# A change to a kernel

A Trainium2 kernel in raw Bass. Each change is traced through the code before it is run; then its result is given, and at the end why.

## The inputs

From the reference program:

~~~python
D_MODEL = 2048
BATCH = 1
SEQ = 256
DEPTH = 1
DEC_BATCH = 8
DEC_SEQ = 8
PAST_LEN = 2048
PAGE_SIZE = 128
N_META = 16
MIX_WIDTH = D_MODEL
GLA_WIDTH = MIX_WIDTH // 2
GLA_HEADS = 4
GLA_DV = GLA_WIDTH // GLA_HEADS
GLA_DK = GLA_DV // 2
GLA_KEY_WIDTH = GLA_HEADS * GLA_DK
GLA_RANK = 16
GLA_GATE_NORM = 16.0
GLA_CHUNK = 64
S5_WIDTH = MIX_WIDTH - GLA_WIDTH
S5_GROUP = 16
S5_GROUPS = S5_WIDTH // S5_GROUP
S5_STATE = 64
N_GROUPS = 4
EXPERTS_PER_GROUP = 8
N_EXPERTS = N_GROUPS * EXPERTS_PER_GROUP
EXPERT_HIDDEN = D_MODEL // 4
TOP_K = 2
EXPERT_BLOCK = 128
EPS = 1e-6
IN_COLS = 2 * GLA_KEY_WIDTH + 2 * GLA_WIDTH + GLA_RANK + S5_WIDTH
kernel_name = 'hymba_gla_s5_hmoe_step'
~~~

The reference program's inputs, by name, type and shape:

~~~text
x_prompt: float32 [1, 256, 2048]
x_sample: float32 [8, 8, 2048]
state_gla: float32 [1, 8, 4, 128, 256]
state_s5_re: float32 [1, 8, 64, 64]
state_s5_im: float32 [1, 8, 64, 64]
meta: float32 [16, 2048]
g_mix: float32 [1, 2048]
w_in: float32 [1, 2048, 4112]
w_gk2: float32 [1, 16, 512]
b_gk: float32 [1, 512]
g_gla: float32 [1, 4, 256]
lam_re: float32 [1, 64, 64]
lam_im: float32 [1, 64, 64]
log_dt: float32 [1, 64]
s5_b_re: float32 [1, 64, 64, 16]
s5_b_im: float32 [1, 64, 64, 16]
s5_c_re: float32 [1, 64, 16, 64]
s5_c_im: float32 [1, 64, 16, 64]
d_skip: float32 [1, 64, 16]
w_glu: float32 [1, 1024, 1024]
b_glu: float32 [1, 1024]
w_out: float32 [1, 2048, 2048]
g_ffn: float32 [1, 2048]
w_rg: float32 [1, 2048, 4]
b_rg: float32 [1, 4]
w_re: float32 [1, 4, 2048, 8]
b_re: float32 [1, 4, 8]
w_gate: float32 [1, 32, 2048, 512]
w_up: float32 [1, 32, 2048, 512]
w_down: float32 [1, 32, 512, 2048]
g_final: float32 [2048]
~~~

## The kernel

This version passes the check below. Parts that the changes do not touch are left out, as marked.

~~~python
import math
from contextlib import ExitStack
import concourse.bass as bass
from concourse import mybir
F32 = mybir.dt.float32
I32 = mybir.dt.int32
U32 = mybir.dt.uint32
BF16 = mybir.dt.bfloat16
ALU = mybir.AluOpType
ACT = mybir.ActivationFunctionType
AX = mybir.AxisListType
D = 2048
KT = D // 128
N_META, SEQ, NSEQ, DSEQ = 16, 256, 8, 8
NPRE = N_META + SEQ
NS = NSEQ * DSEQ
T = NPRE + NS
TO = SEQ + NS
XT_ROWS = T // 3
XW = 256
H, DK, DV = 4, 128, 256
RANK = 16
G, P, GC = 64, 64, 16
NJ = G * P // 128
LC = 4
NCK, NPC, NCO, MC = T // LC, NPRE // LC, TO // LC, N_META // LC
NB = NJ // 4
CL = 32
NCP = (NPRE + CL - 1) // CL
PADT = NCP * CL - NPRE
NCS = NS // CL
NCH = NCP + NCS
SPC = CL // DSEQ
NG, EPG, NE, HID = 4, 8, 32, 512
CAP = 32
EPR = 4
SLOTS = EPR * CAP
NA = 2 * TO
NOVF = (NA - 1) // (CAP + 1)
NROUND = NE // EPR
GPAD = 8
NL = GPAD + NE
NOP = (NOVF + EPR - 1) // EPR
EPS = 1e-6
OFF_Q, OFF_K, OFF_V, OFF_R, OFF_A, OFF_U = 0, 512, 1024, 2048, 3072, 3088
MAGIC = 1.5 * 2.0 ** 23
# ... lines 47 to 49 left out
BIG = 3.0e38
NO_ROW = 4096
ARENA = 53188
TILES = ([("u", c) for c in range(8)] + [("a", 0)] + [("q", h) for h in range(4)] + [("k", h) for h in range(4)]
         + [("v", m) for m in range(8)] + [("r", m) for m in range(2)] + [("gk", h) for h in range(4)]
         + [("r", m) for m in range(2, 8)] + [("glu", c) for c in range(8)])
TIDX = {t: i for i, t in enumerate(TILES)}
CHUNKS = ([("u", i) for i in range(4)] + [("q", i) for i in range(2)] + [("k", i) for i in range(2)]
          + [("v", i) for i in range(4)] + [("r", i) for i in range(4)] + [("glu", i) for i in range(4)]
          + [("out", i) for i in range(8)])
CIDX = {c: i for i, c in enumerate(CHUNKS)}
COL0 = {"u": OFF_U, "q": OFF_Q, "k": OFF_K, "v": OFF_V, "r": OFF_R}
GLA_FRONT = [2 * TIDX[("r", 5)] + c for c in range(6)] + [2 * TIDX[("glu", c)] for c in range(5)]
GLA_BACK = [f + 1 for f in GLA_FRONT]
STATE_TILE, C_TILE = 1, 2
S5_TURN = [12 + 5 * c for c in range(NB)]
S5_IN = [h + 2 for h in S5_TURN]
S5_KEEP = [h + 4 for h in S5_TURN]
S5_OUT = [h + 6 for h in S5_TURN]
class Steps:
    def __init__(self, eng, sem):
        self.eng, self.sem, self.n = eng, sem, 0
    def __call__(self, ins):
        ins.then_inc(self.sem, 1)
        self.n += 1
    def sync(self):
        if self.n:
            self.eng.wait_ge(self.sem, self.n)
class Region:
    def __init__(self, arena, start, size):
        self.arena, self.at, self.end = arena, start, start + size
    def take(self, *shape, parts=128):
        n = int(math.prod(shape))
        a = self.arena[0:parts, self.at:self.at + n]
        self.at += n
        assert self.at <= self.end, (self.at, self.end)
        if len(shape) == 1:
            return a
        names = "abcd"[:len(shape)]
        return a.rearrange(f"p ({' '.join(names)}) -> p {' '.join(names)}", **dict(zip(names[1:], shape[1:])))
def bc(ap, axis, n):
    shape = list(ap.shape)
    assert shape[axis] == 1
    shape[axis] = n
    return ap.broadcast_to(shape)
def build(nc, A):
    ctx = ExitStack()
    with ctx:
        def sem(name):
            return ctx.enter_context(nc.semaphore(name))
        arena = ctx.enter_context(nc.sbuf_tensor("arena", [128, ARENA], F32))
        ps = ctx.enter_context(nc.psum_tensor("ps", [128, 8, 512], F32))
        SIZE_A, SIZE_B, SIZE_C, SIZE_D = 24576, 8192, 5120, 12288
# ... lines 103 to 108 left out
        E = r.take(2, 4, NCK)
        BW = [r.take(2, 4, 128) for _ in range(2)]
        CA = [r.take(2, 4, 128) for _ in range(2)]
# ... lines 112 to 115 left out
        xnT = ra.take(KT, T)
        at_u = ra.at
        U4 = ra.take(NB, 4, NCK)
        qT = ra.take(NCH, H, CL)
        kT = ra.take(NCH, H, CL)
        at_v = ra.at
        vT = ra.take(2, NCH, H * CL)
        rT = ra.take(8, TO)
        aT = ra.take(T)
        at_g = ra.at
        bG = ra.take(NCH, H, CL)
# ... lines 127 to 141 left out
        o_all = Region(arena, at_u, 2688).take(NCH - 1, DV)
# ... lines 143 to 164 left out
        HT = r.take(4, CAP)
# ... lines 166 to 190 left out
        eb = r.take(NCH, H, CL)
        en = r.take(NCH, H, CL)
        at_z = r.at
        zT = r.take(8, TO)
        at_S = r.at
        S = r.take(H, DV)
        BP = r.take(2, NJ, 32)
        CT = r.take(2, 8, 128)
# ... lines 199 to 215 left out
        ident = r.take(128)
# ... lines 217 to 222 left out
        ggla, bgk, bglu = r.take(8), r.take(H), r.take(8)
# ... lines 224 to 229 left out
        KT_ = r.take(128)
# ... lines 231 to 301 left out
        proj_read = sem("proj_read")
# ... lines 303 to 322 left out
        st_added = sem("st_added")
        o_sqrt = sem("o_sqrt")
        o_rstd = sem("o_rstd")
        o_scaled = sem("o_scaled")
        o_turned = sem("o_turned")
        mix_gla = sem("mix_gla")
# ... lines 329 to 332 left out
        hl_copied = sem("hl_copied")
# ... lines 334 to 387 left out
        CB = (2, 3, 5, 6)
        WB = (5, 6)
        YB = (4, 7)
        XB = (2, 3, 5, 6)
        OB = ((0, 1, 4), (5, 6, 4))
        FB = (5, 7)
        TR = [128, 128, 64]
        BU = (2, 3)
        (LR, LI, LDT, DT, X, TH, N_, R_, T1, T2, CARG, MAG, SI, CO, ABR, ABI, DEN, RDEN, FR, FI) = range(20)
        def pr(i):
            return prm[:, i, :]
        par = prm[:, 20, 8:10]
        def st_count(c):
            return 2 * min(c, NCP) + 2 * SPC * max(c - NCP, 0)
        def state_bank(c, s_, h_):
            if c == 0:
                return (2, 3, 6, FB[0])[h_], 0
            return ((2, 3), FB)[s_ % 2][h_ % 2], DV * (h_ // 2)
        hn_rows = nc.dram_tensor("hn_rows", (TO, D), F32, kind="Internal").ap()
        def gate_up(i):
            return ps[:, 1, 256 * (i % 2):256 * (i % 2) + 256].rearrange("p (k x t) -> p k x t", k=4, x=2)
        block = ctx.enter_context(nc.Block())
        def chunk_view(ap):
            return ap.rearrange("p h i -> p (h i)")
        @block.sync
        def _(sp):
# ... lines 414 to 433 left out
            def load_rows(dst, src, t):
                for b in range(2):
                    d_, s_ = (v.rearrange("r (a b w) -> r a b w", b=2, w=XW)[:, :, b] for v in (dst, src))
                    sp.dma_start(d_, s_).then_inc(x_loaded[t], 16)
# ... lines 438 to 476 left out
            def expert_weights(e, first, pieces, fine=False):
                step = 1 if fine else 2
                for j in pieces[::step]:
# ... lines 480 to 488 left out
                    sp.dma_start(arena[:, 2048 * j:2048 * (j + step)],
                                 src[bass.ds(e, 1), :, 2048 * at:2048 * (at + step)].rearrange("e p n -> (e p) n"))\
                        .then_inc(piece_loaded[j], 16)
            sp.wait_ge(st_added, 2 * st_count(NCH))
            sp.dma_start(A["new_gla_prompt"][0, 0].rearrange("h k v -> k h v"), S).then_inc(s_stored, 16)
            for i in range(2):
                sp.dma_start(A["new_gla_sample"][0, SPC * i:SPC * i + SPC].rearrange("s h k v -> k s h v"), sstate[i])\
                    .then_inc(states_stored, 16)
            for i in range(2, 8):
                load_chunk(CIDX[("out", i)])
                if i == 2:
                    sp.wait_ge(mix_gla, 2 * (NCH - 1))
                    sp.wait_ge(states_stored, 32)
                if i < 5:
# ... lines 503 to 522 left out
        def _(pool):
            gp = nc.gpsimd
            st = Steps(pool, pool_steps)
            def keep(ap, pattern, base, mult, count=masks_made):
                st.sync()
                return gp.affine_select(out=ap, in_=ap, compare_op=ALU.is_ge, fill=0.0, base=base,
                                        pattern=pattern, channel_multiplier=mult)
            st(gp.memset(ident, 1.0))
            st(keep(ident, [[-1, 128]], 0, 1))
            st.sync()
            keep(ident, [[1, 128]], 0, -1).then_inc(ident_made, 1)
            def mul(o, a, b):
                st(gp.tensor_tensor(o, a, b, ALU.mult))
            def add(o, a, b):
                st(gp.tensor_tensor(o, a, b, ALU.add))
            def sub(o, a, b):
                st(gp.tensor_tensor(o, a, b, ALU.subtract))
# ... lines 540 to 594 left out
            st(keep(m8, [[-GC, 8]], 0, 1))
            st(keep(m8, [[GC, 8]], GC - 1, -1))
            st.sync()
            p4 = prm[:, 20, 10:14]
            m8v = m8.rearrange("p (a g) -> p a g", g=2)
            st(gp.tensor_tensor(p4.rearrange("p (a g) -> p a g", g=2), m8v[:, 0:2], m8v[:, 2:4], ALU.add))
            st.sync()
            st(gp.tensor_tensor(par, p4[:, 0:2], p4[:, 2:4], ALU.add))
            for m in (qT, kT):
                st(gp.memset(m[:, 0, :, 0:PADT], 0.0))
            st(gp.memset(BP, 0.0))
            st(gp.memset(wgk, 0.0))
            st(gp.memset(wa[:, :, RANK:], 0.0))
            for b in range(2):
                st(gp.memset(Gm[b], 0.0))
            st.sync()
            pool.sem_inc(masks_made, 1)
            pool.wait_ge(trig_ready, 4)
            ab_re, ab_im = AK[:, 0, 0], AK[:, 1, 0]
# ... lines 614 to 634 left out
            def cmul(o, a, e, w):
                t = [x[:, 0:NJ * w].rearrange("p (j w) -> p j w", w=w) for x in tw]
                er, ei = (bc(x.unsqueeze(2), 2, w) for x in e)
                st.sync()
                mul(t[0], a[0], er)
                mul(t[1], a[1], ei)
                mul(t[2], a[0], ei)
                mul(t[3], a[1], er)
                st.sync()
                sub(o[0], t[0], t[1])
                add(o[1], t[2], t[3])
            def cols(tab, a, b):
                return tab[:, 0, :, a:b], tab[:, 1, :, a:b]
            def power(k):
                return AK[:, 0, k - 1], AK[:, 1, k - 1]
            def thin(x):
                return tuple(v.unsqueeze(2) for v in x)
# ... lines 652 to 695 left out
            pool.wait_ge(wr_ready, 1)
            gp.tensor_tensor(Wr, Wr, bc(gT2.unsqueeze(2), 2, NL), ALU.mult).then_inc(wr_ready, 1)
            pool.wait_ge(hl_copied, 2)
            for r_, name in enumerate(("re", "im")):
                pool.dma_start(A[f"new_s5_{name}_prompt"].rearrange("l b (j g) p -> (l b j) (g p)", g=2),
                               hlT[0:NJ, 3 * r_, :]).then_inc(stores, 16)
                dst = A[f"new_s5_{name}_sample"].rearrange("l b (j g) p -> (l b j) (g p)", g=2)
                for m in range(2):
                    pool.dma_start(dst[128 * m:128 * m + 128, :], hlT[:, 3 * r_ + 1 + m, :]).then_inc(stores, 16)
            pool.wait_ge(st_added, 2 * st_count(NCH))
            pool.wait_ge(mix_s5, 8)
            pool.wait_ge(s_stored, 16)
# ... lines 708 to 786 left out
        def _(act):
# ... lines 788 to 794 left out
            def load_table(func):
                st.sync()
                st(sc.activation(warm, ident[0:1, 0:1], func))
# ... lines 798 to 804 left out
            def square(t):
                act.wait_ge(x_loaded[t], (64, 32, 64)[t])
                if t == 2:
                    act.wait_ge(xn_sq, 1)
                ejunk = arena[0:XT_ROWS, D * (t % 2):D * (t % 2) + D]
                sc.activation(ejunk, xr[:, t, :], ACT.Square, accum_out=xss[0:XT_ROWS, 0, t:t + 1]).then_inc(xn_sq, 1)
            def root(t):
                act.wait_ge(xn_rstd, 2 * t + 1)
                sc.activation(xss[0:XT_ROWS, 0, t:t + 1], xss[0:XT_ROWS, 0, t:t + 1], ACT.Sqrt).then_inc(xn_sqrt, 1)
            def part(n):
                t, g = n // 4, n % 4
                act.wait_ge(gmix_loaded, 16)
                act.wait_ge(xn_turned, n + 1)
                for k in range(4):
                    x = sc.activation(xnT[:, 4 * g + k, XT_ROWS * t:XT_ROWS * t + XT_ROWS],
                                      ps[:, XB[n % 4], XT_ROWS * k:XT_ROWS * k + XT_ROWS], ACT.Copy,
                                      scale=gmix[:, 4 * g + k:4 * g + k + 1])
                x.then_inc(xn_ready_act, 1)
# ... lines 823 to 825 left out
            act.wait_ge(xn_rstd, 6)
            sc.activation(xr[:, 2, :], xr[:, 2, :], ACT.Copy, scale=xss[0:XT_ROWS, 1, 2:3]).then_inc(xn_scaled[2], 1)
            load_table(ACT.Exp)
            act.wait_ge(arg_ready, 2)
            sc.activation(pr(MAG), pr(X), ACT.Exp).then_inc(trig_ready, 1)
            sc.activation(MAG4, pr(X), ACT.Exp, scale=float(LC)).then_inc(trig_ready, 1)
            part(9)
            part(11)
            sc.activation(pr(SI), pr(R_), ACT.Sin).then_inc(trig_ready, 1)
            sc.activation(pr(CO), pr(CARG), ACT.Sin).then_inc(trig_ready, 1)
            def copy_states():
                act.wait_ge(prm_turned, 2)
                sc.activation(dR, ps[:, 4, 5 * NJ:6 * NJ], ACT.Copy).then_inc(vec_ready, 1)
                sc.activation(vecs, ps[:, 4, 3 * NJ:3 * NJ + 20], ACT.Copy).then_inc(vec_ready, 1)
                sc.activation(gT2, ps[:, 4, 3 * NJ + 20:3 * NJ + 36], ACT.Copy).then_inc(vec_ready, 1)
                act.wait_ge(xn_turned, 12)
                sc.activation(h0.rearrange("p r b j -> p (r b j)"), ps[:, 7, :], ACT.Copy).then_inc(h0_ready, 1)
            def copy_c():
                for i in range(4):
                    act.wait_ge(pad_turned, i + 1)
                    out = CT[:, i // 2, 4 * (i % 2):4 * (i % 2) + 4, :].rearrange("p c x -> p (c x)")
                    sc.activation(out, ps[:, CB[i], :], ACT.Copy).then_inc(ct_ready, 1)
            def copy_weights(c):
                act.wait_ge(pad_turned, 4 + 2 * c + 1)
                if c >= 2:
                    act.wait_ge(bu_done, c - 1)
                for r_ in range(2):
                    sc.activation(BW[c % 2][:, r_].rearrange("p q s -> p (q s)"), ps[:, WB[r_], :], ACT.Copy)\
                      .then_inc(bt_ready, 1)
            def decay(c):
                if c == 0:
                    act.wait_ge(trig_ready, 4)
                    act.wait_ge(masks_made, 1)
                if c >= 2:
                    act.wait_ge(scanned, 2 * (c - 1))
                for q in range(4):
                    j = 4 * c + q
                    sc.activation(dec[c % 2][:, q], s5mask, ACT.Copy, scale=MAG4[:, j:j + 1]).then_inc(dec_ready, 1)
            def keep_last(c):
                act.wait_ge(rotated, 2 * (c + 1))
                act.wait_ge(h0_ready, 1)
                hp = Hp[c % 2]
                for r_ in range(2):
                    st(sc.activation(hl[:, r_, :, 4 * c:4 * c + 4].rearrange("p s q -> p q s"),
                                     hp[:, r_, :, NPC:NCK + 1:DSEQ // LC], ACT.Copy))
                st.sync()
                for r_ in range(2):
                    sc.activation(hp[:, r_, :, NPC:NCK:DSEQ // LC],
                                  h0[:, r_, :, 4 * c:4 * c + 4].rearrange("p s q -> p q s"), ACT.Copy).then_inc(hl_saved, 1)
            def read_y(c):
                act.wait_ge(h_used, c + 1)
                for q in range(4):
                    for i in range(LC):
                        at = zT[32 * q:32 * q + 32, c, i:TO:LC]
                        y = sc.activation(at, ps[32 * i:32 * i + 32, YB[c % 2], NCO * q:NCO * q + NCO], ACT.Copy)
                y.then_inc(y_read, 1)
            def evacuate(p):
                kind, i = TILES[p]
                act.wait_ge(proj_done, p + 1)
                src = ps[:, p % 2, 0:T]
                if kind == "u":
                    for q in range(4):
                        for t in range(LC):
                            u = sc.activation(U4[32 * t:32 * t + 32, i, q, :], ps[32 * q:32 * q + 32, p % 2, t:T:LC], ACT.Copy)
                    u.then_inc(proj_read, 1)
                elif kind == "a":
                    act.wait_ge(xn_turned, 12)
                    sc.activation(aT, src, ACT.Copy).then_inc(proj_read, 1)
                elif kind in "qkv":
                    if kind == "v" and i == 0:
                        act.wait_ge(xn_turned, 12)
                    if kind == "v":
                        h_, dst = i // 2, vT[:, i % 2].rearrange("p c (h i) -> p c h i", i=CL)
                    else:
                        h_, dst = i, qT if kind == "q" else kT
                    scale = DK ** -0.5 if kind == "q" else 1.0
                    st(sc.activation(dst[:, 0, h_, PADT:CL], src[:, 0:N_META], ACT.Copy, scale=scale))
                    sc.activation(dst[:, 1:, h_, :], src[:, N_META:].rearrange("p (c i) -> p c i", i=CL), ACT.Copy,
                                  scale=scale).then_inc(proj_read, 1)
                elif kind == "gk":
                    act.wait_ge(scanned, 2 * NB)
                    act.wait_ge(hl_saved, 2 * NB)
                    act.wait_ge(vec_ready, 2)
                    st(sc.activation(bG[:, 0, i, PADT:CL], src[:, 0:N_META], ACT.Identity, bias=bgk[:, i:i + 1]))
                    sc.activation(bG[:, 1:, i, :], src[:, N_META:].rearrange("p (c i) -> p c i", i=CL), ACT.Identity,
                                  bias=bgk[:, i:i + 1]).then_inc(proj_read, 1)
                elif kind == "r":
                    sc.activation(rT[:, i, :], src[:, 0:TO], ACT.Silu).then_inc(proj_read, 1)
                else:
                    if i >= 2:
                        act.wait_ge(mix_s5, i - 1)
                    sc.activation(glu_t[i % 2], src[:, 0:TO], ACT.Sigmoid, bias=bglu[:, i:i + 1]).then_inc(proj_read, 1)
            def gates():
                act.wait_ge(rotated, 2 * NB)
                act.wait_ge(proj_read, TIDX[("gk", 3)] + 1)
                act.wait_ge(gate_b, 1)
                flat = [x.rearrange("p c h i -> p (c h i)") for x in (bG, eb, en)]
                sc.activation(flat[2], flat[0], ACT.Abs).then_inc(gate_abs, 1)
                act.wait_ge(gate_abs, 1)
                sc.activation(flat[2], flat[2], ACT.Exp, scale=-1.0).then_inc(gate_abs, 1)
                act.wait_ge(gate_abs, 2)
                sc.activation(flat[2], flat[2], ACT.Ln, bias=1.0).then_inc(gate_abs, 1)
                act.wait_ge(gate_b, 3)
                sc.activation(flat[1], flat[0], ACT.Exp, scale=1.0 / 16).then_inc(gate_exp, 1)
                sc.activation(flat[2], flat[2], ACT.Exp, scale=-1.0 / 16).then_inc(gate_exp, 1)
                act.wait_ge(gate_b, 5)
                sc.activation(flat[0], flat[0], ACT.Exp, scale=1.0 / 16).then_inc(gate_exp, 1)
            def copy_v(c):
                act.wait_ge(front_done, c + 1)
                if c >= 2:
                    act.wait_ge(st_done, st_count(c - 1))
                sc.activation(Vn[c % 2], ps[:, 4, 0:DV], ACT.Copy).then_inc(v_copied, 1)
            def read_o(c):
                if c >= 1:
                    act.wait_ge(o_done, c)
                    st(sc.activation(junk, ps[:, 6, 0:DV], ACT.Square, accum_out=gss[:, c - 1:c]))
                    sc.activation(o_all[:, c - 1, :], ps[:, 6, 0:DV], ACT.Copy).then_inc(o_read, 1)
            def scale_o(chunks):
                for c in chunks:
                    sc.activation(o_all[:, c, :], o_all[:, c, :], ACT.Copy, scale=gss[:, 16 + c:17 + c]).then_inc(o_scaled, 1)
            for p in range(len(TILES)):
                if p == STATE_TILE:
# ... lines 948 to 964 left out
                    for c in range(NCH):
                        if GLA_BACK[c] == h_:
                            read_o(c)
                        if GLA_FRONT[c] == h_:
                            copy_v(c)
                if TILES[p] == ("glu", 5):
                    act.wait_ge(o_sqrt, 1)
                    sc.activation(gss[:, 0:NCH - 1], gss[:, 0:NCH - 1], ACT.Sqrt).then_inc(o_sqrt, 1)
                evacuate(p)
                if TILES[p] == ("glu", 6):
                    act.wait_ge(o_rstd, 1)
                    scale_o(range(5))
                if TILES[p] == ("glu", 7):
                    scale_o(range(5, NCH - 1))
                if TILES[p] == ("gk", 3):
                    gates()
            for i in range(2):
                act.wait_ge(hl_turned, i + 1)
                sc.activation(hlT[:, 3 * i:3 * i + 3, :], ps[:, 2 + i, 0:384].rearrange("p (a b) -> p a b", b=128),
                              ACT.Copy).then_inc(hl_copied, 1)
            load_table(ACT.Sqrt)
            for i in range(8):
                for t in range(3):
                    act.wait_ge(h_added, 3 * i + t + 1)
                    if 3 * i + t:
                        act.wait_ge(h_ss, 3 * i + t)
                    sc.activation(hjunk[0:TR[t]], hrow[0:TR[t], t, 256 * i:256 * i + 256], ACT.Square,
                                  accum_out=ssp[0:TR[t], t, i:i + 1]).then_inc(h_ss, 1)
                for k in range(2):
                    act.wait_ge(hn_turned, 2 * i + k + 1)
                    sc.activation(hT[i % 2][:, k, :], ps[:, 2 + k, 0:TO], ACT.Copy).then_inc(hnT_ready, 1)
            act.wait_ge(h_rstd, 1)
            sc.activation(hss[:, 0:3], hss[:, 0:3], ACT.Sqrt).then_inc(h_rstd, 1)
            act.wait_ge(logits_done, 1)
            sc.activation(logT[:, 1], ps[64:64 + NL, 7, 0:TO], ACT.Copy).then_inc(logitsT_ready, 1)
            act.wait_ge(h_rstd, 3)
            def scale_h(t):
                sc.activation(hn[0:TR[t], t, :], hrow[0:TR[t], t, :], ACT.Copy, scale=hss[0:TR[t], 4 + t:5 + t])\
                  .then_inc(hn_ready, 1)
# ... lines 1004 to 1010 left out
            def expert(m, i, inputs, last=False):
# ... lines 1012 to 1021 left out
                for x in range(2):
                    sc.activation(Os[CAP * i:CAP * i + CAP, 512 * x:512 * x + 512],
                                  ps[CAP * x:CAP * x + CAP, 6 + i % 2, :], ACT.Copy).then_inc(out_a, 1)
            load_table(ACT.Silu)
            expert(0, 0, 0)
# ... lines 1027 to 1043 left out
            def token_root(t):
                act.wait_ge(last_added, 2 * (t + 1))
                sc.activation(hn[0:TR[t], t, :], hrow[0:TR[t], t, :], ACT.Square, accum_out=ssum[0:TR[t], 8 + t:9 + t])\
                  .then_inc(fin_rstd[t], 1)
                act.wait_ge(fin_ss[t], 1)
                sc.activation(ssum[0:TR[t], 8 + t:9 + t], ssum[0:TR[t], 8 + t:9 + t], ACT.Sqrt).then_inc(fin_rstd[t], 1)
# ... lines 1050 to 1057 left out
            act.wait_ge(hsel_done, 1)
            sc.activation(hsel, ps[:, 6, :], ACT.Copy).then_inc(hsel_copied, 1)
            expert(m_last, 3, None, True)
            load_table(ACT.Sqrt)
# ... lines 1062 to 1067 left out
        def _(dve):
            ve = nc.vector
            st = Steps(dve, dve_steps)
            def mean(t):
                v = xss[0:XT_ROWS, 0, t:t + 1]
                dve.wait_ge(xn_sq, t + 1)
                ve.tensor_scalar(v, v, 1.0 / D, EPS, ALU.mult, ALU.add).then_inc(xn_rstd, 1)
            def inverse(t):
                dve.wait_ge(xn_sqrt, t + 1)
                ve.reciprocal(xss[0:XT_ROWS, 1, t:t + 1], xss[0:XT_ROWS, 0, t:t + 1]).then_inc(xn_rstd, 1)
            def scale(t):
                dve.wait_ge(xn_rstd, 2 * t + 2)
                ve.tensor_scalar(xr[:, t, :], xr[:, t, :], xss[0:XT_ROWS, 1, t:t + 1], None, ALU.mult).then_inc(xn_scaled[t], 1)
            def part(n):
                t, g = n // 4, n % 4
                dve.wait_ge(xn_turned, n + 1)
                ve.tensor_tensor(xnT[:, 4 * g:4 * g + 4, XT_ROWS * t:XT_ROWS * t + XT_ROWS],
                                 ps[:, XB[n % 4], 0:4 * XT_ROWS].rearrange("p (k t) -> p k t", k=4),
                                 bc(gmix[:, 4 * g:4 * g + 4].unsqueeze(2), 2, XT_ROWS), ALU.mult).then_inc(xn_ready, 1)
            dve.wait_ge(ldt_loaded, 16)
            ve.tensor_copy(ldt_x, bc(ldt_ld.unsqueeze(2), 2, P)).then_inc(ldt_spread, 1)
            for t in range(2):
                mean(t)
# ... lines 1091 to 1160 left out
            def copy_kernel(c):
                dve.wait_ge(pad_turned, 4 + 2 * c + 1)
                ve.tensor_copy(KT_, ps[:, YB[c % 2], TO:TO + 128]).then_inc(bu_read, 1)
# ... lines 1164 to 1223 left out
            def rotate_back(c):
                dve.wait_ge(scanned, 2 * (c + 1))
                if c >= 2:
                    dve.wait_ge(h_used, c - 1)
                st(ve.tensor_tensor(P1, cs, Gs, ALU.mult))
                st(ve.tensor_tensor(P2, sn, Gs, ALU.mult))
                st.sync()
                p1, p2 = (x.rearrange("p r (q m) -> p r q m", q=4) for x in (P1, P2))
                hp = Hp[c % 2]
                ve.tensor_tensor(hp[:, 0, :, 1:], p1[:, 0], p2[:, 1], ALU.subtract).then_inc(rotated, 1)
                ve.tensor_tensor(hp[:, 1, :, 1:], p1[:, 1], p2[:, 0], ALU.add).then_inc(rotated, 1)
# ... lines 1235 to 1239 left out
            for c in range(NB):
# ... lines 1241 to 1246 left out
                if c < NB - 1:
                    dve.wait_ge(rotated, 2 * (c + 1))
                    powers_c(c + 1)
                    tables(c + 1)
            def flat(x):
                return x.rearrange("p c h i -> p (c h i)")
            dve.wait_ge(proj_read, TIDX[("gk", 3)] + 1)
            ve.memset(bG[:, 0, :, 0:PADT], 0.0).then_inc(gate_b, 1)
            dve.wait_ge(gate_abs, 3)
            dve.wait_ge(gate_b, 1)
# ... lines 1257 to 1281 left out
            ve.tensor_tensor(bs, bc(lasts, 2, DSEQ), bs, ALU.subtract).then_inc(gate_b, 1)
            ve.tensor_tensor(flat(qT), flat(qT), flat(eb), ALU.mult).then_inc(gates_ready, 1)
            dve.wait_ge(gate_exp, 3)
            ve.tensor_tensor(flat(en), flat(en), flat(kT), ALU.mult).then_inc(gates_ready, 1)
            dve.wait_ge(gates_ready, 2)
            ve.tensor_tensor(flat(kT), flat(kT), flat(bG), ALU.mult).then_inc(gates_ready, 1)
            def front(c):
                f = FB[c % 2]
                sample = c >= NCP
                dve.wait_ge(front_done, c + 1)
                if c == 0:
                    dve.wait_ge(h_used, NB)
                if c >= 1:
                    dve.wait_ge(st_done, st_count(c))
                ve.tensor_tensor(PTm[c % 2], ps[:, f, 384:512], cmaskS if sample else cmaskP, ALU.mult)\
                  .then_inc(front_ready, 1)
                if sample:
                    qv = qT[:, c].unsqueeze(2)
                    for h_ in range(H):
                        st(ve.tensor_tensor(qexp[:, h_], bc(qT[:, c, h_:h_ + 1, :], 1, SPC), qmask, ALU.mult))
                    st.sync()
                if sample:
                    ve.tensor_tensor(Kexp, bc(ps[:, f, 256:384].unsqueeze(1), 1, SPC), bc(smask.unsqueeze(2), 2, 128), ALU.mult)\
                      .then_inc(front_ready, 1)
                else:
                    ve.tensor_copy(Kexp[:, 0], ps[:, f, 256:384]).then_inc(front_ready, 1)
            def add_states(c):
                sample = c >= NCP
                for s_ in range(SPC if sample else 1):
                    dve.wait_ge(st_done, st_count(c) + (4 * (s_ // 2) + 3 + s_ % 2 if sample else 2))
                    for h_ in range(H):
                        b_, at = state_bank(c, s_, h_)
                        if sample:
                            dst = sstate[c - NCP][:, s_, h_]
                            dcol = eb[:, c, h_, DSEQ * s_ + DSEQ - 1:DSEQ * s_ + DSEQ]
                        else:
                            dst, dcol = S[:, h_], eb[:, c, h_, CL - 1:CL]
                        if c == 0 and h_ == 0:
                            dve.wait_ge(masks_made, 3)
                        if h_ == 0 and c >= 1:
                            dve.wait_ge(st_added, 2 * st_count(c))
                        ve.scalar_tensor_tensor(out=dst, in0=dst, scalar=dcol, in1=ps[:, b_, at:at + DV], op0=ALU.mult,
                                                op1=ALU.add).then_inc(st_added, 1)
            def gate_s5(c):
                dve.wait_ge(proj_read, TIDX[("glu", c)] + 1)
                dve.wait_ge(z_ready, 1)
                ve.tensor_tensor(mixT[:, 8 + c, :], glu_t[c % 2], zT[:, c, :], ALU.mult).then_inc(mix_s5, 1)
            for c in range(NCH):
                front(c)
                add_states(c)
                kind, i = TILES[GLA_FRONT[c] // 2]
                if kind == "glu":
                    gate_s5(i)
            dve.wait_ge(o_read, NCH - 1)
            g10 = gss[:, 0:NCH - 1]
            ve.tensor_scalar(g10, g10, 1.0 / DV, EPS, ALU.mult, ALU.add).then_inc(o_sqrt, 1)
            gate_s5(5)
            dve.wait_ge(o_sqrt, 2)
            ve.reciprocal(gss[:, 16:16 + NCH - 1], g10).then_inc(o_rstd, 1)
            dve.wait_ge(proj_read, TIDX[("r", 7)] + 1)
            st(ve.tensor_tensor(rT, rT, bc(ggla.unsqueeze(2), 2, TO), ALU.mult))
            gate_s5(6)
            gate_s5(7)
            st.sync()
            for c in range(NCH - 1):
                for hf in range(2):
                    n = 2 * c + hf
                    dve.wait_ge(o_turned, n + 1)
                    dst = mixT[:, hf:8:2, CL * c:CL * c + CL]
                    ve.tensor_tensor(dst, ps[:, XB[n % 4], 0:128].rearrange("p (h i) -> p h i", i=CL),
                                     rT[:, hf:8:2, CL * c:CL * c + CL], ALU.mult).then_inc(mix_gla, 1)
            dve.wait_ge(res_loaded, 48)
            for i in range(8):
# ... lines 1355 to 1481 left out
            def to_diagonals():
                for t in range(3):
                    for k in range(4):
                        src = (destf, ewt)[k // 2][0:TR[t], t, k % 2:k % 2 + 1]
                        ve.tensor_scalar(diag[0:TR[t], t, k, 0:TR[t]], ident[0:TR[t], 0:TR[t]], src, None, ALU.mult)\
                            .then_inc(diag_ready, 1)
            def spread_copies():
                for i, dst in enumerate((slotB, ewtB)):
                    dve.wait_ge(spread_done, i + 1)
                    ve.tensor_copy(dst, ps[:, 4 + 2 * i:6 + 2 * i, 0:TO]).then_inc(spread_copied, 1)
# ... lines 1492 to 1507 left out
            def add_part(m, i, last=False):
                t, j = i // 2, i % 2
                b_ = 2 if last and j else 4
                dve.wait_ge(sc_done, 6 * m + i + 1)
                d_ = hrow[0:TR[t], t, 1024 * j:1024 * j + 1024]
                ve.tensor_tensor(d_, d_, ps[0:TR[t], b_:b_ + 2, :].rearrange("p b c -> p (b c)"), ALU.add)\
                    .then_inc(last_added if last else sc_added, 1)
# ... lines 1515 to 1550 left out
            def x_parts(m):
                for i in range(4):
                    dve.wait_ge(x_turned, 4 * m + i + 1)
                    ve.tensor_tensor(xT[:, 4 * i:4 * i + 4], ps[:, 2 + i % 2, :].rearrange("p (k t) -> p k t", k=4),
                                     bc(gT[:, 4 * i:4 * i + 4].unsqueeze(2), 2, SLOTS), ALU.mult)\
                      .then_inc((xT_a, xT_b)[i % 2], 1)
            def select(m):
                dve.wait_ge(p_ready, 3 * m)
                ve.tensor_scalar(slot, slot, float(SLOTS), None, ALU.add).then_inc(p_step, 1)
                dve.wait_ge(p_step, m)
                for t in range(3):
                    ve.tensor_scalar(Psel[:, t], slot, destf[:, t, 0:1], None, ALU.is_equal).then_inc(p_half, 1)
                dve.wait_ge(p_half, 3 * m + 3)
                for t in range(3):
                    ve.scalar_tensor_tensor(out=Psel[:, t], in0=slot, scalar=destf[:, t, 1:2], in1=Psel[:, t],
                                            op0=ALU.is_equal, op1=ALU.add).then_inc(p_ready, 1)
# ... lines 1567 to 1590 left out
            def last_norm(t):
                rr = slice(0, TR[t])
                x_ = ssum[rr, 8 + t:9 + t]
                dve.wait_ge(fin_rstd[t], 1)
                ve.tensor_scalar(x_, x_, 1.0 / D, EPS, ALU.mult, ALU.add).then_inc(fin_ss[t], 1)
                dve.wait_ge(fin_rstd[t], 2)
                ve.reciprocal(ssum[rr, 12 + t:13 + t], x_).then_inc(fin_ss[t], 1)
                dve.wait_ge(fin_ss[t], 2)
                ve.scalar_tensor_tensor(out=hn[rr, t, :], in0=hrow[rr, t, :], scalar=ssum[rr, 12 + t:13 + t],
                                        in1=gfin[rr], op0=ALU.mult, op1=ALU.mult).then_inc(fin_ready, 1)
# ... lines 1601 to 1656 left out
        def _(pe):
# ... lines 1658 to 1675 left out
            def turn_states():
                pe.wait_ge(prm_ready, 1)
                pe.wait_ge(vec_loaded, 80)
                te.transpose(ps[:, 4, 3 * NJ:3 * NJ + 36], vec_ld, ident[0:36, 0:36])
                te.transpose(ps[:, 4, 5 * NJ:6 * NJ], d_ld.rearrange("j i x -> j (i x)"), ident[0:NJ, 0:NJ])
                pe.wait_ge(c_loaded, 96)
                for m in range(4):
                    mm = te.transpose(ps[:, 7, 128 * m:128 * m + 128], st_ld[:, m, :], ident)
                mm.then_inc(prm_turned, 1)
            def turn_c():
                pe.wait_ge(pad_ready, 1)
                for i in range(4):
                    for x in range(4):
                        mm = te.transpose(ps[:, CB[i], 128 * x:128 * x + 128], pad[:, i // 2, 4 * (i % 2) + x, :], ident)
                    mm.then_inc(pad_turned, 1)
# ... lines 1691 to 1707 left out
            def s5_in(c):
                pe.wait_ge(proj_read, c + 1)
                pe.wait_ge(bt_ready, 2 * (c + 1))
                pe.wait_ge(bu_read, 2 * c + 1)
                te.transpose(ps[:, YB[c % 2], TO:TO + 128], KT_, ident).then_inc(pad_turned, 1)
                for q in range(4):
                    for r_ in range(2):
                        mm = te.matmul(ps[:, BU[r_], NCK * q:NCK * q + NCK], BW[c % 2][:, r_, q, :], U4[:, c, q, :],
                                       start=True, stop=True)
                mm.then_inc(bu_done, 1)
            def s5_out(c):
                pe.wait_ge(hl_saved, 2 * (c + 1))
                if c >= 2:
                    pe.wait_ge(y_read, c - 1)
                for q in range(4):
                    out = ps[:, YB[c % 2], NCO * q:NCO * q + NCO]
                    te.matmul(out, Gm[c % 2][:, q, :], U4[:, c, q, MC:NCK], start=True, stop=False)
                    for r_ in range(2):
                        mm = te.matmul(out, CA[c % 2][:, r_, q, :], Hp[c % 2][:, r_, q, MC:NCK], start=False, stop=(r_ == 1))
                mm.then_inc(h_used, 1)
            def s5_half(h_):
                for c in range(NB):
                    if S5_TURN[c] == h_:
                        s5_turn(c)
                    if S5_IN[c] == h_:
                        s5_in(c)
                    if S5_OUT[c] == h_:
                        s5_out(c)
            def gla_front(c):
# ... lines 1737 to 1745 left out
                if c > NCP:
                    pe.wait_ge(st_added, 2 * st_count(c))
                for hf in range(2):
                    te.transpose(ps[:, 4, 128 * hf:128 * hf + 128], vT[:, hf, c, :], ident)
# ... lines 1750 to 1752 left out
            def gla_back(c):
# ... lines 1754 to 1758 left out
                if c >= 1:
                    pe.wait_ge(st_added, 2 * st_count(c))
                if sample:
                    pe.wait_ge(ss_loaded[c - NCP], 16 * SPC)
                if not sample:
                    states(c, 0, (0, 1)).then_inc(st_done, 1)
# ... lines 1765 to 1776 left out
                else:
                    pe.wait_ge(st_done, st_count(c) + 1)
                    states(c, 0, (2, 3)).then_inc(st_done, 1)
            def states(c, s_, heads):
                for h_ in heads:
                    rows = slice(CL * h_, CL * h_ + CL)
                    b_, at = state_bank(c, s_, h_)
                    mm = te.matmul(ps[:, b_, at:at + DV], Kexp[rows, s_, :], Vn[c % 2][rows], start=True, stop=True)
                return mm
            def sample_states(c, s_):
                if s_:
                    pe.wait_ge(st_added, 2 * st_count(c) + 2 * H)
                n = st_count(c) + 2 * s_
                states(c, s_, (0, 1)).then_inc(st_done, 1)
                states(c, s_ + 1, (0, 1)).then_inc(st_done, 1)
                pe.wait_ge(st_done, n + 1)
                states(c, s_, (2, 3)).then_inc(st_done, 1)
                pe.wait_ge(st_done, n + 2)
                states(c, s_ + 1, (2, 3)).then_inc(st_done, 1)
            def gla_half(h_):
                for c in range(NCH):
                    if c >= NCP and GLA_BACK[c] + 1 == h_:
                        sample_states(c, 2)
                    if GLA_BACK[c] == h_:
                        gla_back(c)
                    if GLA_FRONT[c] == h_:
                        gla_front(c)
            for p, (kind, i) in enumerate(TILES):
# ... lines 1805 to 1809 left out
                if p >= 2:
                    pe.wait_ge(proj_read, p - 1)
                n = CIDX[(kind, i // 2)] if kind in ("u", "q", "k", "v", "r", "glu") else None
                if n is not None and i % 2 == 0:
# ... lines 1814 to 1819 left out
                if kind == "gk":
                    pe.wait_ge(proj_read, TIDX[("a", 0)] + 1)
                for k in range(kt):
                    if k == (kt // 2 if kt > 1 else 0):
# ... lines 1824 to 1827 left out
                    out = ps[:, p % 2, 0:T]
                    if kind == "a":
                        x = 32 * (k % 4)
                        mm = te.matmul(ps[x:x + 32, p % 2, 0:T], wa[:, k, :], xnT[:, k, :], start=(k < 4), stop=(k >= kt - 4),
                                       skip_group_check=True)
                    elif kind == "gk":
                        mm = te.matmul(out, wgk[:, DK * i:DK * i + DK], aT, start=True, stop=True)
                    else:
                        w = ring[n % 2][:, 0:256 * kt].rearrange("p (k n) -> p k n", n=256)[:, k, 128 * (i % 2):128 * (i % 2) + 128]
                        x = zT[:, k, :] if kind == "glu" else xnT[:, k, N_META:T] if kind == "r" else xnT[:, k, :]
                        o = out if kind not in ("r", "glu") else out[:, 0:TO]
                        mm = te.matmul(o, w, x, start=(k == 0), stop=(k == kt - 1))
                mm.then_inc(proj_done, 1)
            pe.wait_ge(hl_saved, 2 * NB)
            pe.wait_ge(st_added, 2 * st_count(NCH))
            for r_ in range(2):
                te.transpose(ps[0:NJ, 2 + r_, 0:128], hl[:, r_, 0, :], ident)
                for m in range(2):
                    mm = te.transpose(ps[:, 2 + r_, 128 + 128 * m:256 + 128 * m],
                                      hl[:, r_, 1 + 4 * m:5 + 4 * m, :].rearrange("p s j -> p (s j)"), ident)
                mm.then_inc(hl_turned, 1)
            pe.wait_ge(hl_copied, 2)
            for c in range(NCH - 1):
                pe.wait_ge(o_scaled, c + 1)
                for hf in range(2):
                    n = 2 * c + hf
                    if n >= 4:
                        pe.wait_ge(mix_gla, n - 3)
                    te.transpose(ps[:, XB[n % 4], 0:128], o_all[:, c, 128 * hf:128 * hf + 128], ident).then_inc(o_turned, 1)
            def turn_h(i):
                if i:
                    pe.wait_ge(hnT_ready, 2 * i)
                pe.wait_ge(h_added, 3 * i + 2)
                for k in range(2):
                    for t in range(2):
                        te.transpose(ps[:, 2 + k, 128 * t:128 * t + 128],
                                     hrow[:, t, 256 * i + 128 * k:256 * i + 128 * k + 128], ident)
                pe.wait_ge(h_added, 3 * i + 3)
                for k in range(2):
                    te.transpose(ps[:, 2 + k, SEQ:TO], hrow[0:NS, 2, 256 * i + 128 * k:256 * i + 128 * k + 128],
                                 ident[0:NS, 0:NS]).then_inc(hn_turned, 1)
            def logits(i):
                pe.wait_ge(wr_ready, 2)
                pe.wait_ge(hnT_ready, 2 * i + 2)
                for k in range(2):
                    mm = te.matmul(ps[64 * k:64 * k + NL, 7, 0:TO], Wr[:, 2 * i + k, :], hT[i % 2][:, k, :],
                                   start=(i == 0), stop=(i == 7), skip_group_check=True)
                return mm
            pe.wait_ge(mix_s5, 8)
            pe.wait_ge(mix_gla, 2 * (NCH - 1))
            for i in range(8):
                n = CIDX[("out", i)]
# ... lines 1880 to 1925 left out
            def name_first_rows():
                pe.wait_ge(p_ready, 3)
                for t in range(3):
                    te.matmul(ps[:, 3, 0:1], Psel[0:TR[t], t, :], tokf[0:TR[t], t:t + 1], start=(t == 0), stop=False)
                pe.wait_ge(p_half, 3)
                for t in range(3):
                    mm = te.matmul(ps[:, 3, 0:1], Psel2[0:TR[t], t, :], tokf[0:TR[t], t:t + 1], start=False, stop=(t == 2))
                mm.then_inc(rows_named, 1)
            def name_rows(m):
                pe.wait_ge(p_ready, 3 * (m + 1))
                for t in range(3):
                    mm = te.matmul(ps[:, 3, 0:1], Psel[0:TR[t], t, :], tokf[0:TR[t], t:t + 1], start=(t == 0), stop=(t == 2))
                mm.then_inc(rows_named, 1)
            def turn_rows(m, loads=None, quarters=range(4)):
                first = isinstance(m, int) and m == 0
                pe.wait_ge(rows_loaded, 16 * (m + 1) if loads is None else 16 * (loads + 1))
                for i in quarters:
                    if i == 2:
                        pe.wait_ge(xT_a, 2 * m + 1)
                    if i == 3:
                        pe.wait_ge(xT_b, 2 * m + 1)
                    for k in range(4):
                        mm = te.transpose(ps[:, 2 + i % 2, SLOTS * k:SLOTS * (k + 1)], (xrow0 if first else xrow)[:, 4 * i + k:D:KT], ident)
                    mm.then_inc(x_turned, 1)
            def spread():
                pe.wait_ge(diag_ready, 12)
                for k in range(4):
                    for t in range(3):
                        mm = te.matmul(ps[:, 4 + k, 128 * t:128 * t + TR[t]], ones[0:TR[t], :],
                                       diag[0:TR[t], t, k, 0:TR[t]], start=True, stop=True)
                    if k % 2:
                        mm.then_inc(spread_done, 1)
# ... lines 1958 to 2091 left out
_INS = ["x_prompt", "x_sample", "state_gla", "state_s5_re", "state_s5_im", "meta", "g_mix", "w_in", "w_gk2", "b_gk",
        "g_gla", "lam_re", "lam_im", "log_dt", "s5_b_re", "s5_b_im", "s5_c_re", "s5_c_im", "d_skip", "w_glu", "b_glu",
        "w_out", "g_ffn", "w_rg", "b_rg", "w_re", "b_re", "w_gate", "w_up", "w_down", "g_final"]
_OUTS = {"y_prompt": (1, 256, 2048), "y_sample": (8, 8, 2048), "new_gla_prompt": (1, 1, 4, 128, 256),
         "new_s5_re_prompt": (1, 1, 64, 64), "new_s5_im_prompt": (1, 1, 64, 64), "new_gla_sample": (1, 8, 4, 128, 256),
         "new_s5_re_sample": (1, 8, 64, 64), "new_s5_im_sample": (1, 8, 64, 64)}
def kernel(**inputs):
# ... lines 2099 to 2104 left out
    for name in _INS:
        a = _np.ascontiguousarray(inputs[name])
        arrays[f"in_{name}"] = a
        args[name] = nc.dram_tensor(f"in_{name}", a.shape, _mybir.dt.from_np(a.dtype), kind="ExternalInput").ap()
    for name, shape in _OUTS.items():
        args[name] = nc.dram_tensor(f"out_{name}", shape, _mybir.dt.float32, kind="ExternalOutput").ap()
# ... lines 2111 to 2114 left out
~~~

## The check

Each version is built for the chip and then run in the instruction-level simulator with its race detector on. The run must end, and the outputs must be finite and agree with the reference within bounds. A version can fail by a data race, a semaphore race, a deadlock, NaN or inf, wrong values, a read of memory that it has not written, or a refusal by the build. The simulator fills memory that was never written with NaN and refuses most reads of bytes that still belong to an earlier tile.

## Change 1, to the kernel above

~~~diff
--- before.py
+++ after.py
@@ -59,7 +59,7 @@
           + [("out", i) for i in range(8)])
 CIDX = {c: i for i, c in enumerate(CHUNKS)}
 COL0 = {"u": OFF_U, "q": OFF_Q, "k": OFF_K, "v": OFF_V, "r": OFF_R}
-GLA_FRONT = [2 * TIDX[("r", 5)] + c for c in range(6)] + [2 * TIDX[("glu", c)] for c in range(5)]
+GLA_FRONT = [2 * TIDX[("r", 5)] + c for c in range(6)] + [2 * TIDX[("glu", c)] for c in range(4)] + [2 * TIDX[("glu", 4)] + 1]
 GLA_BACK = [f + 1 for f in GLA_FRONT]
 STATE_TILE, C_TILE = 1, 2
 S5_TURN = [12 + 5 * c for c in range(NB)]
@@ -601,7 +601,7 @@
             st.sync()
             st(gp.tensor_tensor(par, p4[:, 0:2], p4[:, 2:4], ALU.add))
             for m in (qT, kT):
-                st(gp.memset(m[:, 0, :, 0:PADT], 0.0))
+                st(gp.memset(m[:, 0, :, 0:CL if m is qT else PADT], 0.0))
             st(gp.memset(BP, 0.0))
             st(gp.memset(wgk, 0.0))
             st(gp.memset(wa[:, :, RANK:], 0.0))
@@ -894,14 +894,17 @@
                 elif kind in "qkv":
                     if kind == "v" and i == 0:
                         act.wait_ge(xn_turned, 12)
+                    if kind == "q":
+                        sc.activation(qT[:, 1:, i, :], src[:, 0:TO].rearrange("p (c i) -> p c i", i=CL), ACT.Copy,
+                                      scale=DK ** -0.5).then_inc(proj_read, 1)
+                        return
                     if kind == "v":
                         h_, dst = i // 2, vT[:, i % 2].rearrange("p c (h i) -> p c h i", i=CL)
                     else:
-                        h_, dst = i, qT if kind == "q" else kT
-                    scale = DK ** -0.5 if kind == "q" else 1.0
-                    st(sc.activation(dst[:, 0, h_, PADT:CL], src[:, 0:N_META], ACT.Copy, scale=scale))
-                    sc.activation(dst[:, 1:, h_, :], src[:, N_META:].rearrange("p (c i) -> p c i", i=CL), ACT.Copy,
-                                  scale=scale).then_inc(proj_read, 1)
+                        h_, dst = i, kT
+                    st(sc.activation(dst[:, 0, h_, PADT:CL], src[:, 0:N_META], ACT.Copy))
+                    sc.activation(dst[:, 1:, h_, :], src[:, N_META:].rearrange("p (c i) -> p c i", i=CL), ACT.Copy)\
+                      .then_inc(proj_read, 1)
                 elif kind == "gk":
                     act.wait_ge(scanned, 2 * NB)
                     act.wait_ge(hl_saved, 2 * NB)
@@ -925,6 +928,8 @@
                 sc.activation(flat[2], flat[2], ACT.Exp, scale=-1.0).then_inc(gate_abs, 1)
                 act.wait_ge(gate_abs, 2)
                 sc.activation(flat[2], flat[2], ACT.Ln, bias=1.0).then_inc(gate_abs, 1)
+            def gate_factors():
+                flat = [x.rearrange("p c h i -> p (c h i)") for x in (bG, eb, en)]
                 act.wait_ge(gate_b, 3)
                 sc.activation(flat[1], flat[0], ACT.Exp, scale=1.0 / 16).then_inc(gate_exp, 1)
                 sc.activation(flat[2], flat[2], ACT.Exp, scale=-1.0 / 16).then_inc(gate_exp, 1)
@@ -971,13 +976,15 @@
                     act.wait_ge(o_sqrt, 1)
                     sc.activation(gss[:, 0:NCH - 1], gss[:, 0:NCH - 1], ACT.Sqrt).then_inc(o_sqrt, 1)
                 evacuate(p)
-                if TILES[p] == ("glu", 6):
+                if TILES[p] == ("glu", 5):
                     act.wait_ge(o_rstd, 1)
                     scale_o(range(5))
-                if TILES[p] == ("glu", 7):
+                if TILES[p] == ("glu", 6):
                     scale_o(range(5, NCH - 1))
                 if TILES[p] == ("gk", 3):
                     gates()
+                if TILES[p] == ("r", 2):
+                    gate_factors()
             for i in range(2):
                 act.wait_ge(hl_turned, i + 1)
                 sc.activation(hlT[:, 3 * i:3 * i + 3, :], ps[:, 2 + i, 0:384].rearrange("p (a b) -> p a b", b=128),
@@ -1305,9 +1312,9 @@
                       .then_inc(front_ready, 1)
                 else:
                     ve.tensor_copy(Kexp[:, 0], ps[:, f, 256:384]).then_inc(front_ready, 1)
-            def add_states(c):
+            def add_states(c, which=None):
                 sample = c >= NCP
-                for s_ in range(SPC if sample else 1):
+                for s_ in which or range(SPC if sample else 1):
                     dve.wait_ge(st_done, st_count(c) + (4 * (s_ // 2) + 3 + s_ % 2 if sample else 2))
                     for h_ in range(H):
                         b_, at = state_bank(c, s_, h_)
@@ -1326,22 +1333,25 @@
                 dve.wait_ge(proj_read, TIDX[("glu", c)] + 1)
                 dve.wait_ge(z_ready, 1)
                 ve.tensor_tensor(mixT[:, 8 + c, :], glu_t[c % 2], zT[:, c, :], ALU.mult).then_inc(mix_s5, 1)
-            for c in range(NCH):
+            for c in range(NCH - 1):
                 front(c)
                 add_states(c)
                 kind, i = TILES[GLA_FRONT[c] // 2]
                 if kind == "glu":
                     gate_s5(i)
+                    if i == 0:
+                        st(ve.tensor_tensor(rT, rT, bc(ggla.unsqueeze(2), 2, TO), ALU.mult))
+            front(NCH - 1)
+            add_states(NCH - 1, range(2))
             dve.wait_ge(o_read, NCH - 1)
             g10 = gss[:, 0:NCH - 1]
             ve.tensor_scalar(g10, g10, 1.0 / DV, EPS, ALU.mult, ALU.add).then_inc(o_sqrt, 1)
-            gate_s5(5)
+            gate_s5(4)
             dve.wait_ge(o_sqrt, 2)
             ve.reciprocal(gss[:, 16:16 + NCH - 1], g10).then_inc(o_rstd, 1)
-            dve.wait_ge(proj_read, TIDX[("r", 7)] + 1)
-            st(ve.tensor_tensor(rT, rT, bc(ggla.unsqueeze(2), 2, TO), ALU.mult))
-            gate_s5(6)
-            gate_s5(7)
+            add_states(NCH - 1, range(2, SPC))
+            for i in range(5, 8):
+                gate_s5(i)
             st.sync()
             for c in range(NCH - 1):
                 for hf in range(2):
@@ -1834,10 +1844,19 @@
                         mm = te.matmul(out, wgk[:, DK * i:DK * i + DK], aT, start=True, stop=True)
                     else:
                         w = ring[n % 2][:, 0:256 * kt].rearrange("p (k n) -> p k n", n=256)[:, k, 128 * (i % 2):128 * (i % 2) + 128]
-                        x = zT[:, k, :] if kind == "glu" else xnT[:, k, N_META:T] if kind == "r" else xnT[:, k, :]
-                        o = out if kind not in ("r", "glu") else out[:, 0:TO]
+                        x = zT[:, k, :] if kind == "glu" else xnT[:, k, N_META:T] if kind in "qr" else xnT[:, k, :]
+                        o = out if kind not in ("q", "r", "glu") else out[:, 0:TO]
                         mm = te.matmul(o, w, x, start=(k == 0), stop=(k == kt - 1))
                 mm.then_inc(proj_done, 1)
+            pe.wait_ge(st_added, 2 * st_count(NCH))
+            for c in range(NCH - 1):
+                pe.wait_ge(o_scaled, c + 1)
+                for hf in range(2):
+                    n = 2 * c + hf
+                    if n >= 4:
+                        pe.wait_ge(mix_gla, n - 3)
+                    te.transpose(ps[:, XB[n % 4], 0:128], o_all[:, c, 128 * hf:128 * hf + 128], ident).then_inc(o_turned, 1)
+            pe.wait_ge(mix_gla, 2 * (NCH - 1) - 2)
             pe.wait_ge(hl_saved, 2 * NB)
             pe.wait_ge(st_added, 2 * st_count(NCH))
             for r_ in range(2):
@@ -1846,17 +1865,11 @@
                     mm = te.transpose(ps[:, 2 + r_, 128 + 128 * m:256 + 128 * m],
                                       hl[:, r_, 1 + 4 * m:5 + 4 * m, :].rearrange("p s j -> p (s j)"), ident)
                 mm.then_inc(hl_turned, 1)
-            pe.wait_ge(hl_copied, 2)
-            for c in range(NCH - 1):
-                pe.wait_ge(o_scaled, c + 1)
-                for hf in range(2):
-                    n = 2 * c + hf
-                    if n >= 4:
-                        pe.wait_ge(mix_gla, n - 3)
-                    te.transpose(ps[:, XB[n % 4], 0:128], o_all[:, c, 128 * hf:128 * hf + 128], ident).then_inc(o_turned, 1)
             def turn_h(i):
                 if i:
                     pe.wait_ge(hnT_ready, 2 * i)
+                else:
+                    pe.wait_ge(hl_copied, 2)
                 pe.wait_ge(h_added, 3 * i + 2)
                 for k in range(2):
                     for t in range(2):
~~~

### Trace

1. The hunks in order.
 - `GLA_FRONT`: chunk 10's front moves by one half; `GLA_BACK` follows.
 - Pool memset: `qT` chunk 0 is zeroed over 32 columns instead of `PADT` = 16.
 - ACT `evacuate`: q fills chunks 1 to 10 only, with one instruction and one `proj_read`; k and v lose the explicit scale 1.0.
 - `gates` splits; `gate_factors` runs after tile ("r", 2).
 - `scale_o` moves one glu tile earlier.
 - `add_states` takes `which`.
 - DVE tail: chunk 10's states are split around the o norm, the `rT`·`ggla` product moves to c = 6, and the gates are redistributed.
 - PE projection: q reads `xnT[:, k, N_META:T]` into 320 columns.
 - PE tail: the o transposes (banks 2, 3, 5, 6) go ahead of the hl transposes (banks 2, 3); `hl_copied` is awaited in `turn_h(0)`.

2. Numbers. NPRE = 272, T = 336, TO = 320, NCP = 9, NCH = 11, SPC = 4. Tile indices: q 9–12, gk 27–30, r2 31, r5 34, r7 36, glu 37–44. Fronts were 68–73, 74, 76, 78, 80, 82; the last becomes 83. Backs are 69–74, 75, 77, 79, 81, and now 84. `st_count(9)` = 18, `st_count(10)` = 26, `st_count(11)` = 34.

3. Do the q shapes fit? The moving operand has 336−16 = 320 columns, `o` is `out[:, 0:TO]`, and the evacuation reads `src[:, 0:TO]` as 10×32 into `qT[:, 1:, i, :]`, also 10×32. `kind in "qr"` is true for "q" and "r" only; "gk" is not a substring and has its own branch. The early `return` leaves nothing undone, and `proj_read` still rises once per tile.

4. Who writes `qT[:, 0, :, 16:32]` now? The Pool memset, in the same instruction that already zeroed columns 0 to 15. It is followed by `st.sync()` and `pool.sem_inc(masks_made, 1)`. ACT waits `masks_made` in `decay(0)`, long before its gk `proj_read`, and DVE reaches `flat(qT)` only after that `proj_read`. The zero pad took this same chain. Zero times a finite `eb` is zero, and o is read for chunks 1 to 10 only (`if c >= 1`). No NaN and no lost value here.

5. Can the `gates` split hang? At tile 30 ACT does Abs, Exp and Ln, taking `gate_abs` to 3. At tile 31 it evacuates r2, needing `proj_done` 32. PE needs `proj_read` 30 there, which is met by tile 29. The first GLA front is at half 68, tile 34, so PE does not need the factors at tile 31. `gate_factors` then waits `gate_b` 3 and 5 as before. The Silu writes `rT[:, 2]`, now possibly during the DVE scan; `rT`, `bG`, `eb` and `en` are separate takes, though the scan's own scratch is in left-out lines.

6. Chunk 10 across three engines. At half 83 PE's `gla_front(10)` waits `st_added` 52, which is `add_states(9)`; that needs `st_done` 26, completed by `sample_states(9, 2)` at half 82. ACT at tile 41 runs `copy_v(10)` on `front_done` 11, then evacuates glu4 needing `mix_s5` 3. DVE has done gates 0 to 3 at c = 6 to 9. No cycle so far.

7. At half 84 `gla_back(10)` runs (its body is partly left out); `sample_states(c, 0)` takes `st_done` from 26 to 30. DVE's `add_states(10, range(2))` waits 29 and 30, both met, and brings `st_added` to 52+8 = 60. At half 85 `sample_states(10, 2)` waits 2·26+8 = 60, met before DVE reaches the rest. Both `range(2)` and `range(2, SPC)` are truthy, so `which or` does not fall through.

8. Does the o norm deadlock? ACT at tile 42 does `read_o(10)` first (half 84), giving `o_read` 10, and then waits `o_sqrt` 1. DVE waits `o_read` 10 after `add_states(10, range(2))`, which needs nothing of ACT beyond tile 41. It increments `o_sqrt`, does `gate_s5(4)` (`proj_read` 42, given at tile 41), waits `o_sqrt` 2 and makes `o_rstd`. ACT evacuates glu5 on `mix_s5` 4, then scales chunks 0 to 4 on `o_rstd` 1. glu6 needs `mix_s5` 5, met by gate 4. glu7 needs 6, that is `gate_s5(5)`, which follows the second states (`st_done` 33 and 34 from half 85). Every link moves forward.

9. Is the moved `rT` product early? It follows `gate_s5(0)`, which waits `proj_read` 38, above the 37 that covers r7. It is counted by `st`, and `st.sync()` still stands before the mix loop. `gk` evacuation on ACT waited `vec_ready` 2 before that point, so the same order to the vectors holds.

10. PSUM under the moved o transposes. PE waits `st_added` 68, so DVE has finished with state banks 2, 3, 5 and 7. Bank 6 held o; ACT's last read precedes `o_scaled` 1 in ACT's strict FIFO, and `o_scaled` was reached through `o_read`, `o_sqrt` and `o_rstd`. Reuse waits `mix_gla` n−3. The Trainium skill's PSUM page makes any two engines in one bank and quadrant a collision, so the hl step matters: n = 16 and 17 use banks 2 and 3, and `mix_gla` 18 means both were read. Transposes 18 and 19 sit in banks 5 and 6, apart from hl.

11. The moved `hl_copied` wait. It also fenced banks 0 and 1 before the out projection. PE still waits `mix_s5` 8, whose last gate waits `proj_read` 45, so ACT's glu reads are done. Banks 5 and 6 are covered by `mix_gla` 20. Banks 2 and 3 are next rewritten in `turn_h(0)`, now behind `hl_copied` 2. Pool's stores wait `hl_copied` 2, which needs only `mix_gla` 18 and ACT past glu7; nothing printed in that chain needs Pool.

12. Does anything rewrite `hl` once `mix_gla` moves? `mix_gla` 20 used to imply hl was transposed and copied; now it does not. SP waits `mix_gla` 20 and `states_stored` 32 at out chunk 2 before loads in left-out lines, and DVE writes `mixT[:, 0:8]` before hl is read. The placements of `hl`, `hlT` and `mixT` are left out, so no overlap is shown. This remains the open point.

13. Weighing. Counts, shapes, banks and waits close on every printed path, with no cycle found. The riskiest new access is the hl transpose into banks 2 and 3 behind DVE's mix reads, closed by `pe.wait_ge(mix_gla, 2 * (NCH - 1) - 2)` and, on the far side, by `pe.wait_ge(hl_copied, 2)`. The unseen placement of `hl` could still give a race. The forecast is a pass.

Verdict before the run: it passes the check (chance of passing: 76 in 100).

### Result

The version passed the check. It also gave the right result on a Trainium2 chip.

## Why change 1 passed

A near version failed with a data race:

~~~text
PsumBankConflict: PSUM bank conflict (core 0): PE WRITE(ps) and the earlier DVE READ(ps) both use PSUM bank 2, partitions 0-31, and nothing orders them: the earlier instruction is DVE instruction #516 and engine PE is only synchronized with DVE instructions through #513.
[cut]
~~~

From that version to this one:

~~~diff
--- before.py
+++ after.py
@@ -1849,4 +1849,5 @@
                         mm = te.matmul(o, w, x, start=(k == 0), stop=(k == kt - 1))
                 mm.then_inc(proj_done, 1)
+            pe.wait_ge(st_added, 2 * st_count(NCH))
             for c in range(NCH - 1):
                 pe.wait_ge(o_scaled, c + 1)
~~~

The place most easily broken is the o transposes that now run first in PE's tail. Their first target is `XB[0]`, bank 2. DVE now makes `o_rstd` before `add_states(NCH - 1, range(2, SPC))`, whose s_ = 2 reads banks 2 and 3 and whose s_ = 3 reads 5 and 7. ACT's `scale_o` waits only `o_rstd` 1, so `o_scaled` tells PE nothing about those reads. The glu evacuations do not help: PE's last tile waits `proj_read` 43, and ACT's glu7, which needs `mix_s5` 6 from after those reads, comes later.

The added `pe.wait_ge(st_added, 2 * st_count(NCH))` waits for 68, reached only after DVE's last state addition. The near version differs by that line alone. Its message names a PE write and DVE #516's read in bank 2, with PE synchronized through #513: likely the first transpose and the s_ = 2, head 2 addition, with #513 the reciprocal and the head 0 and head 1 additions between.

In the older order the `st_added` wait before the hl transposes covered the o transposes behind them. The rule is the message's; the Trainium skill's PSUM page agrees that two engines in one bank and quadrant collide. The passing version was right on the chip; the near version on a chip is not run.

The trace in hindsight. Step 10 decided it: "PE waits `st_added` 68, so DVE has finished with state banks 2, 3, 5 and 7" is the line the near version lacked, and 2 · 34 = 68 recounts. Step 13 ranked another access first, the hl transposes into banks 2 and 3; the run that failed shows the o transposes behind the split states were the live danger, and the trace did not follow why `o_scaled` fails to cover them. The pass settles, in the simulator, the doubt of step 12 over `hl` and `mixT`, and step 5's over the scan scratch; both rested on left-out lines. Steps 6 to 8 leaned on partly printed `gla_front` and `gla_back`.

To carry over. When a reader's PSUM reads are split around the step that signals the next stage, and transposes into those banks move ahead of an older wait, check that the transposes wait on a count that covers the last read and not only on the earlier signal.
